# A change to a kernel

A Trainium2 kernel in raw Bass. Each change is traced through the code before it is run; then its result is given, and at the end why.

## The inputs

From the reference program:

~~~python
D_MODEL = 1024
BATCH = 1
SEQ = 512
DEPTH = 1
CHUNK = 64
N_MEM = 256
D_MIX = D_MODEL
D_RNN = D_MIX // 2
D_ATT = D_MIX - D_RNN
N_RNN_BLOCKS = 8
RNN_BLOCK = D_RNN // N_RNN_BLOCKS
CONV_WIDTH = 4
RG_LRU_C = 8.0
N_ATT_HEADS = 8
ATT_HEAD_DIM = D_ATT // N_ATT_HEADS
LEFT_CHUNKS = 8
BAND = (LEFT_CHUNKS + 1) * CHUNK
REL_CLIP = 128
N_XHEADS = 4
XHEAD_DIM = D_MODEL // N_XHEADS
N_GROUPS = 4
EXPERTS_PER_GROUP = 8
N_EXPERTS = N_GROUPS * EXPERTS_PER_GROUP
TOP_K = 2
D_EXPERT = D_MODEL // 2
MOE_BLOCK = 128
D_IN_PROJ = 2 * D_RNN + 3 * D_ATT
EPS = 1e-6
NEG_INF = -1e30
DEPTH_2 = 2
GRID_W = 64
D_MIX_2 = D_MODEL
GROUP_W = D_MIX_2 // 4
HEAD_DIM = 64
CONV_A_WIDTH = 31
GQA_HEADS = GROUP_W // HEAD_DIM
GQA_KV_HEADS = 2
CHUNK_2 = 128
SGU_GROUPS = GROUP_W // HEAD_DIM
SGU_GROUP_DIM = GROUP_W // SGU_GROUPS
MLA_HEADS = GROUP_W // HEAD_DIM
MLA_Q_LORA = 3 * D_MODEL // 16
MLA_KV_LORA = D_MODEL // 8
MLA_NOPE = 64
MLA_ROPE = 32
MLA_V = GROUP_W // MLA_HEADS
Q_BLOCK = 128
def setup_inputs(seed=0):
    out = dict(first_inputs(seed))
    for name, value in second_inputs(seed + 1).items():
        if name != "x":
            out[name + "_2"] = value
    return out
def setup_inputs(seed=0):
    import zlib
    import numpy as np
    out = dict(_drawn_inputs(seed))
    spreads = {}
    factors = {'rnn_ba': 5.763,
     'rnn_bx': 4.884,
     'gn_rnn_w': 2.887,
     'gn_att_w': 2.697,
     'ln2_w': 8.0,
     'mem_norm_w': 5.959,
     'router_group_b': 4.363,
     'router_expert_b': 5.729,
     'final_norm_w': 2.753,
     'conv_a_b_2': 8.0,
     'ln_a_g_2': 8.0,
     'ln_a_b_2': 8.0,
     'qk_norm_q_2': 8.0,
     'qk_norm_k_2': 8.0,
     'sgu_ln_g_2': 8.0,
     'sgu_ln_b_2': 8.0,
     'sgu_b_2': 8.0,
     'mla_q_norm_2': 8.0,
     'mla_kv_norm_2': 8.0,
     'ffn_conv_b_2': 6.622}
    for name, (base, spread) in spreads.items():
        noise = np.random.default_rng([zlib.crc32(name.encode()), seed]).standard_normal(out[name].shape)
        drawn = base * np.exp(spread * noise) if base else spread * noise
        out[name] = jnp.asarray(drawn.astype(out[name].dtype))
    for name, factor in factors.items():
        out[name] = (out[name] * factor).astype(out[name].dtype)
    return out
~~~

## The kernel

This version passes the check below. Parts that the changes do not touch are left out, as marked.

~~~python
from contextlib import ExitStack
import numpy as np
import concourse.bass as bass
from concourse import mybir
F32 = mybir.dt.float32
F32R = mybir.dt.float32r
U32 = mybir.dt.uint32
ALU = mybir.AluOpType
ACT = mybir.ActivationFunctionType
AX = mybir.AxisListType
P = 128
T = 512
TT = T // P
D = 1024
DC = D // P
MEM = 256
HALF = 512
HC = HALF // P
# ... lines 19 to 42 left out
PARTS = ((0, 8), (8, 14), (14, FC))
# ... lines 44 to 50 left out
COLS1 = [("ln1", DC), ("conv_w", CONV * HC), ("conv_b", HC), ("ba", HC), ("bx", HC), ("lam", HC),
         ("gn_rnn", HC), ("gn_att", HC), ("ln2", DC), ("mem", DC), ("ln3", DC), ("final", DC),
         ("lnin_g", DC), ("lnin_b", DC)]
COLS2 = [("ca_w", CONVA * GC), ("ca_b", GC), ("la_g", GC), ("la_b", GC), ("qn", 1), ("kn", 1),
         ("sg_g", GC), ("sg_b", GC), ("mq", 2), ("mkv", 1), ("mix_g", DC), ("mix_b", DC),
         ("fc_w", 3 * 2 * FC), ("fc_b", 2 * FC), ("ffn_g", DC), ("ffn_b", DC)]
C1, N1 = layout(COLS1)
C2, N2 = layout(COLS2)
CONSTS = [("ident", P), ("ones", P), ("lower", P), ("pair", P), ("perm", P), ("perm32", P), ("desc", EPG), ("count", P), ("tok", 2 * TT)]
CK, NK = layout(CONSTS)
A_V, A_XK, A_XV, A_XQ = 16, 24, 32, 40
# ... lines 62 to 67 stand in the diff
    def do(self, ins):
        self.n += 1
        ins.then_inc(self.own, 1)
        self.last = (self.own, self.n)
        return self.last
    def tell(self, ins, sem, base=0):
        self.told[sem.name] = self.told.get(sem.name, 0) + 1
        ins.then_inc(sem, 1)
        self.last = (sem, base + self.told[sem.name])
        return self.last
    def wait(self, step=None):
        sem, n = step or self.last
        self.eng.wait_ge(sem, n)
def build(nc, A, out):
    with ExitStack() as ctx:
        def sb(name, shape, dt=F32):
            return ctx.enter_context(nc.sbuf_tensor(name, shape, dt))
        def sem(name):
            return ctx.enter_context(nc.semaphore(name))
        bank = [ctx.enter_context(nc.psum_tensor(f"bank{i}", [P, T], F32)) for i in range(8)]
        with ExitStack() as places:
# ... lines 89 to 91 left out
            WHL = [place(f"split_weights{i}", [P, 2, 8, 256]) for i in range(2)]
# ... lines 93 to 99 left out
        S = sb("S", [P, FC, T])
        H = sb("H", [P, DC, T])
        MKV = sb("MKV", [P, 8, T])
        QKVG = sb("QKVG", [P, 16, T])
        X = sb("X", [P, DC, T])
# ... lines 105 to 110 left out
        stats = sb("stats", [P, 4, 32])
# ... lines 112 to 122 left out
        KM = MKV[:, 0:4, :].rearrange("p a (b m) -> p (a b) m", m=MEM)
        VM = MKV[:, 4:8, :].rearrange("p (a b) n -> p a (b n)", a=2)
        XR, XC, RG, IG, AD = (S[:, 4 * i:4 * i + 4, :] for i in range(5))
        MT = AUX[:, 0:4, :].rearrange("p a (b m) -> p (a b) m", m=MEM)
        MLO, MHI = (AUXR[:, 4 * i:4 * i + 4, :].rearrange("p a (b m) -> p (a b) m", m=MEM) for i in range(2))
        MSQ = S[:, 16:20, :].rearrange("p a (b m) -> p (a b) m", m=MEM)
        MSUM, MRSTD = S[:, 20, 0:MEM], S[:, 21, 0:MEM]
        LN1, HN = [S[:, c, :] for c in range(DC)], S[:, 8:16, :]
        BIAS = H[:, :, :]
        MIX, MIXL = AUXR[:, 0:8, :], [SP[:, c, :] for c in (16, 17, 18, 19, 4, 5, 6, 7)]
        add_base = {2 * DC: 10, 3 * DC: 16}
        s_const = sem("const_landed")
        s_x = [sem(f"x_or_y_landed{i}") for i in range(4)]
        s_mem = sem("mem_landed")
        s_gates = sem("gate_weights_landed")
        s_biasd = sem("bias_dma")
        s_bias = sem("bias_and_iota_ready")
# ... lines 140 to 152 stand in the diff
        ext = sb("ext", [P, NEXT])
        ext_dram = nc.dram_tensor("ext_scratch", (HEADS, NEXT), F32).ap()
        ext_copies = nc.dram_tensor("ext_copies", (P, HEADS, NEXT), F32).ap()
        att_cfg = []
        def halves(j, t):
            return [(2 * j + i, slice(64 * i, 64 * i + 64), slice(t * P, (t + 1) * P)) for i in range(2)]
        pairs = []
        for j in range(HEADS // 2):
            for t in range(TT):
                keys = (t + 1) * P
                pairs.append(dict(
                    j=j, t=t, keys=keys,
                    scores=[(Q[r, j, tt], K[r, j, 0:keys]) for h, r, tt in halves(j, t)],
                    bias=[H[:, h, T - keys:T] for h, r, tt in halves(j, t)],
                    values=[(r, lambda kt, h=h: V[:, kt, h * 64:(h + 1) * 64]) for h, r, tt in halves(j, t)]))
        att_cfg.append(dict(pairs=pairs, depth=1, sems=att, dest=lambda c: S[:, 12 + c, :]))
        units = []
        QX = QKVG[:, 0:8, :]
        for h in range(XHEADS):
            for t in range(TT):
                units.append(dict(
                    scores=[(QX[:, 2 * h + c, t * P:(t + 1) * P], KM[:, 2 * h + c, :]) for c in range(2)],
                    keys=MEM, t=t, bias=None, pt=h % 2,
                    values=[(5 + c, slice(0, P), lambda kt, f=(2 * h + c) * P: VM[:, kt, f:f + P]) for c in range(2)],
                    out=[(2 * h, 5), (2 * h + 1, 6)] if t == TT - 1 else []))
        att_cfg.append(dict(units=units, sems=att, base=(HEADS * TT, HEADS // 2), dest=lambda c: XH[:, c, :], scale=float(D // XHEADS) ** -0.5))
        SS = S[:, 0:4, :]
# ... lines 180 to 200 left out
        def rt(*dims):
# ... lines 202 to 204 left out
            half, at = divmod(rt_at[0], T)
# ... lines 206 to 240 left out
        def as_f32(a):
            return a.bitcast(F32)
# ... lines 243 to 269 left out
        def moe_sync(sp):
            sp.wait_ge(wl_done, UA)
# ... lines 272 to 295 left out
        def moe_gpsimd(pool, st):
# ... lines 297 to 302 left out
            def gather(i, index):
                pool.indirect_dma_start(XB[i], None, rows_dram, bass.IndirectOffsetOnAxis(index, 0), bounds_check=T - 1, oob_is_err=False).then_inc(xb_landed[i], 16)
# ... lines 305 to 317 left out
        def moe_tensor(pe):
# ... lines 319 to 361 left out
            def down(i, s, first, to=2):
                for k in range(HC):
                    for h in range(2):
                        half = h if first else 1 - h
# ... lines 366 to 454 left out
        def moe_vector(dve, st):
# ... lines 456 to 493 left out
            step(dve.tensor_tensor(flat_tok, flat_hots, const("tok", 2 * TT)[:, :, None].to_broadcast([P, 2 * TT, EXPERTS]), ALU.mult))
            dve.wait_ge(routed, 2)
            before = bank[6][:, 0:TT * EXPERTS].rearrange("p (t n) -> p t n", n=EXPERTS)
# ... lines 497 to 550 left out
                step(dve.tensor_tensor(tok_more, hot_more, const("tok", 2 * TT)[:, :, None].to_broadcast([P, 2 * TT, 16]), ALU.mult))
# ... lines 552 to 555 left out
            def build(i, tok):
                return dve.tensor_scalar(SPREAD[i], IOTA, tok, None, ALU.is_equal).then_inc(c_built, 1)
            def y_low(p, of=2):
                r, other = slice(SLOT * p, SLOT * p + SLOT), slice(SLOT * (1 - p), SLOT * (1 - p) + SLOT)
                dve.tensor_tensor(YL[r, 0:512], bank[of][r, :], as_f32(YH[r, 0:512]), ALU.subtract)
                return dve.tensor_tensor(YL[r, 512:1024], bank[of][other, :], as_f32(YH[r, 512:1024]), ALU.subtract).then_inc(ys_laid, 1)
# ... lines 562 to 647 left out
        def moe_scalar(act, st):
# ... lines 649 to 663 left out
            def lay_x(i):
                act.activation(XBT[i], bank[4][:, :].rearrange("p (c s) -> p c s", s=SLOT), ACT.Copy).then_inc(x_laid, 1)
            def gate():
                act.activation(SG, bank[6][SLOT:P, :], ACT.Silu).then_inc(sg_done, 1)
            def lay_product(i):
                act.activation(AT[i], bank[5][:, 0:256].rearrange("p (c s) -> p c s", s=SLOT), ACT.Copy).then_inc(a_laid, 1)
            def lay_y(p, of=2):
                r, other = slice(SLOT * p, SLOT * p + SLOT), slice(SLOT * (1 - p), SLOT * (1 - p) + SLOT)
                act.activation(YH[r, 0:512], bank[of][r, :], ACT.Copy)
                act.activation(YH[r, 512:1024], bank[of][other, :], ACT.Copy).then_inc(ys_laid, 1)
# ... lines 674 to 680 left out
            for b in range(EXPERTS):
# ... lines 682 to 685 left out
                if b == EXPERTS - 1:
                    for g in range(UA, UA + 2):
                        act.dma_start(raw_half(g).rearrange("p k n -> p (k n)"), unit_source(g)).then_inc(half_landed[g % 2], 16)
# ... lines 689 to 742 left out
        SUM = sum_sq
# ... lines 744 to 758 left out
        g_sq, g_stat, g_rstd, g_n, g_turned, g_rot = (sem(f"gqa_{n}") for n in ("squared", "stat", "rstd", "normed", "turned", "rotated"))
        m_sq, m_stat, m_rstd, m_n, m_turned, m_rot = (sem(f"mla_{n}") for n in ("squared", "stat", "rstd", "normed", "turned", "rotated"))
        mix_done, oc_done, oa_done, mix_high, mix_low = sem("sgu_mixed"), sem("o_c_done"), sem("o_a_done"), sem("mix_high"), sem("mix_low")
        r_done, r_free = sem("layer_res_done"), sem("layer_res_added")
        half_landed = [sem(f"half_slot_landed{i}") for i in range(2)]
        wh_done, wl_done, xh_done = sem("weights_high"), sem("weights_low"), sem("x_high")
        xl_done, ph_done, pl_done = sem("x_low"), sem("product_high"), sem("product_low")
        f_done, f_free, f_silu, f_act = sem("up_tiles"), sem("up_tiles_convolved"), sem("silu_ready"), sem("ffn_product")
        latt = {k: sem(f"{k}_layer") for k in ("scored", "shifted", "expd", "normed", "turned", "laid", "summed", "att_out", "att_low")}
# ... lines 768 to 785 left out
        for p, (lo, hi) in enumerate(PARTS):
# ... lines 787 to 801 left out
        a_used += [(sem_, base + 2 * u + 2) for sem_, base in ((res_done, 0), (tile_done, A_XQ), (res_done, DC)) for u in range(4)]
        assert len(a_used) == UA
        def unit_used(g):
            l, kind, a, b = units[g]
            if kind == "stage":
                return a_used[g]
            if kind == "in":
                return t_done, tile_no(l, IN_UNITS[a][-1]) + 1
            if kind == "out":
                return r_done, l * NR_DONE + 2 * a + 2
            n = g - UA - l * NU - NF
            if kind == "up":
                return f_done, l * 2 * FC + 2 * ups.index(n) + 2
            return r_done, l * NR_DONE + DC + 2 * downs.index(n) + 2
# ... lines 816 to 821 left out
        def unit_source(g):
# ... lines 823 to 831 left out
            lo, hi = PARTS[a]
            return A["ffn_w_down"][l, :, 4 * lo * 256 + b * (hi - lo) * 256:4 * lo * 256 + (b + 1) * (hi - lo) * 256]
        def raw_half(g):
            return ring[0][:, 4 * (g % 2):4 * (g % 2) + 4, :].rearrange("p a (b n) -> p (a b) n", n=256)[:, 0:k_chunks(g), :]
# ... lines 836 to 852 left out
        l_cfg = dict(pairs=l_pairs, depth=2, sems=latt, dest=lambda c: XH[:, att_chunk[c], :], low=True)
        def layer_sync(sp):
# ... lines 855 to 858 left out
            for l in range(L2):
# ... lines 860 to 867 left out
                for g in range(4):
                    src = A["sgu_b"][l, g:g + 1, :]
                    sp.dma_start(sgb[64 * (g % 2):64 * (g % 2) + 64, g // 2, :], src.to_broadcast([64, P])).then_inc(s_small, 16)
                for g in range(UA + l * NU, UA + (l + 1) * NU):
                    if g >= UA + 2:
                        sp.wait_ge(wl_done, g - 1)
                        sp.dma_start(raw_half(g).rearrange("p k n -> p (k n)"), unit_source(g)).then_inc(half_landed[g % 2], 16)
            for c in range(0, DC, 2):
                sp.wait_ge(ln_ready, (2 * L2 - 1) * DC + c + 2)
                sp.dma_start(out.rearrange("(k p) t -> p k t", p=P)[:, c:c + 2, :], X[:, c:c + 2, :]).then_inc(s_out, 16)
            sp.wait_ge(s_out, 16 * DC // 2)
        def layer_gpsimd(pool, st):
            for l in range(L2):
# ... lines 881 to 892 left out
                for kv in range(2):
                    half = 1 - kv
                    pool.dma_start(K2[64 * half:64 * half + 64, kv, :], KG[64 * kv:64 * kv + 64, :]).then_inc(keys_landed, 16)
# ... lines 896 to 904 left out
        def layer_tensor(pe):
            pe.wait_ge(s_tab, 16)
            for l in range(L2):
# ... lines 908 to 921 left out
                def in_unit(a):
                    g = UA + l * NU + a
                    pe.wait_ge(wl_done, g + 1)
# ... lines 925 to 975 left out
                for half, name in enumerate(("vf0", "vf1")):
                    acc = free_tile(name)
                    for t in range(2):
                        tok = slice((2 * half + t) * P, (2 * half + t + 1) * P)
# ... lines 980 to 1029 left out
                for m in range(N_OUT):
                    g = UA + l * NU + N_IN + m
                    pe.wait_ge(wl_done, g + 1)
# ... lines 1033 to 1054 left out
                def layernorm(use, a, b, last_add):
# ... lines 1056 to 1059 left out
                    pe.matmul(acc[:, :], ones, X[:, DC - 1, :], start=False, stop=True).then_inc(ln_stat, 1)
# ... lines 1061 to 1066 left out
                for n, (kind, a, b) in enumerate(ffn):
                    g = UA + l * NU + NF + n
                    ks = k_chunks(g)
                    pe.wait_ge(wl_done, g + 1)
# ... lines 1071 to 1103 left out
        def unit_low(dve, st, g):
            ks, nc_ = k_chunks(g), unit_cols(g)
            w = WHL[g % 2]
            dve.wait_ge(wh_done, g + 1)
            st.tell(dve.tensor_tensor(w[:, 1, 0:ks, 0:nc_], raw_half(g)[:, :, 0:nc_], as_f32(w[:, 0, 0:ks, 0:nc_]), ALU.subtract), wl_done)
        def unit_high(act, st, g):
            ks, nc_ = k_chunks(g), unit_cols(g)
            act.wait_ge(half_landed[g % 2], 16 * (g // 2 + 1))
            if g >= 2:
                act.wait_ge(*unit_used(g - 2))
            st.tell(act.activation(WHL[g % 2][:, 0, 0:ks, 0:nc_], raw_half(g)[:, :, 0:nc_], ACT.Copy), wh_done)
# ... lines 1115 to 1120 left out
        def layer_vector(dve, st):
# ... lines 1122 to 1139 left out
            def normed(use, a, b, g, low=None, bias=None):
# ... lines 1141 to 1158 left out
            for l in range(L2):
# ... lines 1160 to 1169 left out
                def conv(a, b):
                    for n in range(a, b):
                        i = order[n]
                        for c in range(GC):
                            o = i - CONVA // 2
                            w = col2(l, "ca_w", i * GC + c)
                            lo, hi = max(0, -o), T - max(0, o)
# ... lines 1177 to 1272 left out
                def convolve(j, m):
# ... lines 1274 to 1276 left out
                    src, dst = bank[n % 4], QKVG[:, b, :]
# ... lines 1278 to 1313 left out
        def layer_scalar(act, st):
# ... lines 1315 to 1319 left out
            def normed(use, a, b, unit, split=True):
# ... lines 1321 to 1323 left out
                st.do(act.activation(rstd[:, :], rstd[:, :], ACT.Ln, bias=eps[:, 1:2])); st.wait()
                st.tell(act.activation(rstd[:, :], rstd[:, :], ACT.Exp, scale=-0.5), ln_rstd)
                def bias(c):
# ... lines 1327 to 1344 left out
            for l in range(L2):
                g0 = UA + l * NU
                act.wait_ge(s_small, 16 * 9 * (l + 1))
                def evac(name, *parts, func=ACT.Copy):
                    act.wait_ge(t_done, tile_no(l, name) + 1)
                    for i, (dst, rows) in enumerate(parts):
                        ins = act.activation(dst, tile_bank(l, name)[rows, :], func)
                        st.tell(ins, t_free) if i == len(parts) - 1 else st.do(ins)
# ... lines 1353 to 1378 left out
                def roots(stat, done, before, rs, scales, banks):
                    for i, (r, s, b) in enumerate(zip(rs, scales, banks)):
                        act.wait_ge(stat, before + i + 1)
# ... lines 1382 to 1390 left out
                def small_mean2(sems, a, r):
                    act.wait_ge(sems["stat"], 2 * l + 1)
                    st.tell(act.activation(r, bank[a][:, :], ACT.Square, scale=1.0 / GW), sems["mean2"])
                def small_root(sems, r, k=None):
# ... lines 1395 to 1400 left out
                    st.tell(act.activation(r, r, ACT.Exp, scale=-0.5), sems["rstd"])
# ... lines 1402 to 1479 left out
        def _(sp):
            for i in range(4):
                sp.dma_start(X[:, 2 * i:2 * i + 2, :].rearrange("p a t -> p (a t)"), A["xT"][:, 2 * T * i:2 * T * (i + 1)]).then_inc(s_x[i], 16)
            sp.dma_start(konst[:, :], A["konst"]).then_inc(s_const, 16)
            sp.dma_start(cols[:, :], A["cols"]).then_inc(s_const, 16)
            for g in range(UA):
                if g >= 2:
                    sp.wait_ge(wl_done, g - 1)
                sp.dma_start(raw_half(g).rearrange("p k n -> p (k n)"), unit_source(g)).then_inc(half_landed[g % 2], 16)
# ... lines 1489 to 1493 left out
                if g == 28:
                    sp.wait_ge(att["scored"], 48)
                    load_expert(sp, EWD[0], "expert_down_w", 0, d_landed[0])
                    sp.wait_ge(att["summed"], 48)
# ... lines 1498 to 1503 left out
        def _(pool):
# ... lines 1505 to 1508 left out
            for g, w in enumerate(("rnn_wa", "rnn_wx")):
                for half in range(2):
                    pool.dma_start(gatew[64 * half:64 * half + 64, g, :, 64 * half:64 * half + 64],
                                   A[w].rearrange("(c h) i o -> h i c o", h=2)[half]).then_inc(s_gates, 16)
# ... lines 1513 to 1519 left out
            pool.wait_ge(tile_done, 4)
            pool.dma_start(ext_copies, bass.AP(ext_dram.tensor, 0, [[0, P], [NEXT, HEADS], [1, NEXT]])).then_inc(s_biasd, 16)
            pool.wait_ge(s_biasd, 48)
            pool.wait_ge(tile_done, A_XK)
# ... lines 1524 to 1528 left out
        def pe_pairs(pe, cfg, l, first=None, fill=None):
            s, pairs = cfg["sems"], cfg["pairs"]
            before, outs = 2 * len(pairs) * l, len(pairs) // TT * l
            for step in range(len(pairs) + 2):
                p = step
                if p < len(pairs):
                    x = pairs[p]
                    if first:
                        first("scores", p)
                    for i, (q, k) in enumerate(x["scores"]):
                        if p >= cfg["depth"]:
                            pe.wait_ge(s["shifted"], before + 2 * (p - cfg["depth"]) + i + 1)
                        pe.matmul(bank[2 * (p % cfg["depth"]) + i][:, 0:x["keys"]], q, k, start=True, stop=True).then_inc(s["scored"], 1)
                p = step - 2
                if 0 <= p:
                    x = pairs[p]
                    t = slice(x["t"] * P, (x["t"] + 1) * P)
                    if first:
                        first("values", p)
                    pe.wait_ge(s["laid"], before + 2 * p + 2)
                    if x["t"] == 0 and x["j"] >= 2:
                        pe.wait_ge(s["att_out"], outs + x["j"] - 1)
                        if "low" in cfg:
                            pe.wait_ge(s["att_low"], outs + x["j"] - 1)
                    last = x["keys"] // P - 1
                    for kt in range(last + 1):
                        for i, (r, v) in enumerate(x["values"]):
                            mm = pe.matmul(bank[7 - x["j"] % 2][r, t], v(kt), PT[:, i, kt, t], start=(kt == 0), stop=(kt == last))
                            if kt == last:
                                mm.then_inc(s["summed"], 1)
                if fill:
                    fill(step)
                p = step - 1
                if 0 <= p < len(pairs):
                    x = pairs[p]
                    if first:
                        first("turn", p)
                    for i in range(2):
                        u = 2 * p + i
                        pe.wait_ge(s["normed"], before + u + 1)
                        if p:
                            pe.wait_ge(s["laid"], before + u - 1)
                        for kt in range(x["keys"] // P):
                            mm = pe.transpose(bank[4 + i][:, kt * P:(kt + 1) * P], SS[:, u % 4, kt * P:(kt + 1) * P], ident)
                        mm.then_inc(s["turned"], 1)
        def dve_pairs(dve, st, cfg, l, inside=None, low=None):
            s = cfg["sems"]
            before, outs = 2 * len(cfg["pairs"]) * l, len(cfg["pairs"]) // TT * l
            def out_low(j):
                dve.wait_ge(s["att_out"], outs + j + 1)
                dst, high = low(j)
                st.tell(dve.tensor_tensor(dst, bank[7 - j % 2][:, :], high, ALU.subtract), s["att_low"])
            for p, x in enumerate(cfg["pairs"]):
                n = x["keys"]
                for i in range(2):
                    u = 2 * p + i
                    dve.wait_ge(s["scored"], before + u + 1)
                    if p >= 2:
# ... lines 1587 to 1595 stand in the diff
                for i in range(2):
                    u = 2 * p + i
                    dve.wait_ge(s["expd"], before + u + 1)
                    st.do(dve.reciprocal(stats[:, 2, u:u + 1], stats[:, 1, u:u + 1]))
                    st.wait()
                    st.tell(dve.tensor_scalar(SS[:, u % 4, 0:n], SS[:, u % 4, 0:n], stats[:, 2, u:u + 1], None, ALU.mult), s["normed"])
                if inside:
                    inside(p)
                if low and p >= TT + 2 and (p - 2) % TT == 0:
                    out_low((p - 2) // TT - 1)
            if low:
                out_low(len(cfg["pairs"]) // TT - 1)
        def act_pairs(act, st, cfg, l, inside=None):
            s, pairs = cfg["sems"], cfg["pairs"]
            before = 2 * len(pairs) * l
            for step in range(len(pairs) + 2):
                p = step
                if p < len(pairs):
# ... lines 1614 to 1622 stand in the diff
                    n = x["keys"]
                    for i in range(2):
                        u = 2 * p + i
                        act.wait_ge(s["turned"], before + u + 1)
                        if p >= TT:
                            act.wait_ge(s["summed"], before + u - 2 * TT + 1)
                        st.tell(act.activation(PT[:, i, 0:n // P, x["t"] * P:(x["t"] + 1) * P],
                                               bank[4 + i][:, 0:n].rearrange("p (k t) -> p k t", t=P), ACT.Copy), s["laid"])
                p = step - 2
                if 0 <= p and pairs[p]["t"] == TT - 1:
                    act.wait_ge(s["summed"], before + 2 * p + 2)
                    j = pairs[p]["j"]
                    st.tell(act.activation(cfg["dest"](j), bank[7 - j % 2][:, :], ACT.Copy), s["att_out"])
                if inside and step < len(pairs):
# ... lines 1637 to 1642 left out
        def pe_attention(pe, cfg, fill):
            s, units = cfg["sems"], cfg["units"]
            before, outs = cfg["base"]
            for step in range(len(units) + 3):
                fill(step)
                u = step
                if u < len(units):
                    x = units[u]
                    if u >= 3:
                        pe.wait_ge(s["shifted"], before + u - 2)
                    for i, (q, k) in enumerate(x["scores"]):
                        mm = pe.matmul(bank[u % 3][:, 0:x["keys"]], q, k, start=(i == 0), stop=(i == len(x["scores"]) - 1))
                    mm.then_inc(s["scored"], 1)
                u = step - 2
                if 0 <= u < len(units):
                    x = units[u]
                    pe.wait_ge(s["normed"], before + u + 1)
                    if u >= 2:
                        pe.wait_ge(s["laid"], before + u - 1)
                    for kt in range(x["keys"] // P):
                        mm = pe.transpose(bank[3 + u % 2][:, kt * P:(kt + 1) * P], SS[:, u % 3, kt * P:(kt + 1) * P], ident)
                    mm.then_inc(s["turned"], 1)
                for u in cross_values(step):
                    x = units[u]
                    t = slice(x["t"] * P, (x["t"] + 1) * P)
                    pe.wait_ge(s["laid"], before + u + 1)
# ... lines 1669 to 1674 left out
                    mm.then_inc(s["summed"], 1)
        def dve_attention(dve, st, cfg, fill):
            s, units = cfg["sems"], cfg["units"]
            before, outs = cfg["base"]
            def out_low(h):
                for c, b in units[TT * h + TT - 1]["out"]:
                    dve.wait_ge(s["att_out"], outs + c + 1)
                    st.tell(dve.tensor_tensor(SP[:, 12 + c, :], bank[b][:, :], as_f32(XH[:, c, :]), ALU.subtract), cross_low)
            for step in range(len(units) + 1):
                fill(step)
                u = step
                if u < len(units):
                    x = units[u]
                    n = x["keys"]
                    dve.wait_ge(s["scored"], before + u + 1)
                    if u >= 3:
                        dve.wait_ge(s["turned"], before + u - 2)
                    if x["bias"]:
                        aux, h = x["bias"]
                        st.tell(dve.tensor_tensor(SS[:, u % 3, 0:n], bank[u % 3][:, 0:n], aux[:, h, T - n:T], ALU.add), s["shifted"])
                        st.wait()
                        st.tell(dve.tensor_reduce(stats[:, 0, u:u + 1], SS[:, u % 3, 0:n], AX.X, ALU.max, negate=True), s["shifted_max"])
                    else:
                        st.tell(dve.tensor_scalar(SS[:, u % 3, 0:n], bank[u % 3][:, 0:n], RS2_SCORE[:, x["t"]:x["t"] + 1], None, ALU.mult, ALU.min,
                                                  accum_out=stats[:, 0, u:u + 1]), s["shifted"])
                u = step - 1
                if 0 <= u:
                    n = units[u]["keys"]
                    dve.wait_ge(s["expd"], before + u + 1)
                    st.do(dve.reciprocal(stats[:, 2, u:u + 1], stats[:, 1, u:u + 1]))
                    st.wait()
                    st.tell(dve.tensor_scalar(SS[:, u % 3, 0:n], SS[:, u % 3, 0:n], stats[:, 2, u:u + 1], None, ALU.mult), s["normed"])
# ... lines 1707 to 1709 left out
        def act_attention(act, st, cfg, fill):
            s, units = cfg["sems"], cfg["units"]
            before, outs = cfg["base"]
            for step in range(len(units) + 3):
                fill(step)
                u = step
                if u < len(units):
                    x = units[u]
                    n = x["keys"]
                    act.wait_ge(s["shifted_max"] if x["bias"] else s["shifted"], before + u + 1)
                    st.tell(act.activation(SS[:, u % 3, 0:n], SS[:, u % 3, 0:n], ACT.Exp, bias=stats[:, 0, u:u + 1],
                                           scale=1.0 if x["bias"] else -1.0, accum_out=stats[:, 1, u:u + 1]), s["expd"])
                u = step - 2
                if 0 <= u < len(units):
                    x = units[u]
                    n = x["keys"]
                    act.wait_ge(s["turned"], before + u + 1)
                    if u >= 2 * TT:
                        act.wait_ge(s["summed"], before + u - 2 * TT + 1)
# ... lines 1729 to 1731 left out
                if 0 <= u and units[u]["out"]:
                    act.wait_ge(s["summed"], before + u + 1)
# ... lines 1734 to 1736 left out
        def _(pe):
            def split_unit(g, n0, done, free, count, n=T, before=None, order=tuple(range(DC)), together=False):
                pe.wait_ge(wl_done, g + 1)
# ... lines 1740 to 1745 left out
                hi, lo = count
# ... lines 1747 to 1761 left out
            def token_unit(g, n0, tt, hi, lo):
                pe.wait_ge(wl_done, g + 1)
                w = WHL[g % 2]
                for t in range(tt):
                    if n0 + t >= 4:
                        pe.wait_ge(tile_free, n0 + t - 3)
                    tok = slice(t * P, (t + 1) * P)
                    for k in range(DC):
                        for q, (u, x) in enumerate(((0, hi(k)), (0, lo(k)), (1, hi(k)))):
                            mm = pe.matmul(bank[(n0 + t) % 4][:, 0:256], x[:, tok], w[:, u, k, :], start=(k == 0 and q == 0), stop=(k == DC - 1 and q == 2))
                    mm.then_inc(tile_done, 1)
            pe.wait_ge(s_const, 32)
            def rms(name, parts, acc=bank[7]):
                for i, (sem_, n, x) in enumerate(parts):
                    pe.wait_ge(sem_, n)
                    mm = pe.matmul(acc[:, :], ones, x, start=(i == 0), stop=(i == len(parts) - 1))
                mm.then_inc(a_stat, 1)
            rms("ln1", ((a_add, 5, LN1[0]), (a_sq, 7, LN1[6]), (a_sq, 8, LN1[7])))
            xin = (lambda k: XH[:, k, :], lambda k: XL[:, k, :])
            tiles = lambda n: dict(n0=n, done=tile_done, free=tile_free)
            split_unit(0, **tiles(0), count=xin, before=lambda k: pe.wait_ge(a_lo, k + 1), together=True)
# ... lines 1783 to 1785 left out
            pe.matmul(bank[4][:, 0:MEM], ones, MSUM, start=True, stop=True).then_inc(mem_stat, 1)
# ... lines 1787 to 1794 left out
            pe.wait_ge(s_gates, 64)
            gates(0)
            split_unit(3, **tiles(6), count=xin)
            gates(1)
            gates(2)
            split_unit(4, **tiles(8), count=xin)
            gates(3)
            for g in range(5, 8):
                split_unit(g, **tiles(2 * g), count=xin)
            token_unit(8, A_V, TT, *xin)
# ... lines 1805 to 1828 stand in the diff
            mixed = (lambda k: MIX[:, k, :], lambda k: MIXL[k])
            split_unit(18, **res(0), count=mixed, before=lambda k: pe.wait_ge(a_lo, DC + k + 1), together=True)
            for u in range(1, 4):
                split_unit(18 + u, **res(2 * u), count=mixed)
            xq = (lambda k: XH[:, k, :], lambda k: SP[:, 8 + k, :])
            def token_squares(parts):
                for sem_, n, x in parts:
                    pe.wait_ge(sem_, n)
                for t in range(TT):
                    for i, (sem_, n, x) in enumerate(parts):
# ... lines 1839 to 1841 left out
            split_unit(22, **tiles(A_XQ), count=xq, before=lambda k: pe.wait_ge(a_lo, 2 * DC + k + 1), together=True)
            token_squares(((a_add, 16, SUM), (a_sq, 24, square[1])))
            for u in range(1, 3):
                split_unit(22 + u, **tiles(A_XQ + 2 * u), count=xq)
            pe.wait_ge(tile_free, A_XQ + 6)
            def last_queries(step):
                if step == 2:
                    split_unit(25, **tiles(A_XQ + 6), count=xq)
                    pe.wait_ge(tile_free, A_XQ + DC)
            pe_attention(pe, att_cfg[1], last_queries)
            xo = (lambda k: XH[:, k, :], lambda k: SP[:, 12 + k, :])
            split_unit(26, **res(8), count=xo, before=lambda k: pe.wait_ge(cross_low, k + 1), together=True)
# ... lines 1854 to 1863 left out
            token_squares(((a_add, 22, SUM), (a_sq, 32, square[1])))
# ... lines 1865 to 1868 left out
        def _(dve):
# ... lines 1870 to 1888 left out
            def normed_split(stat, before, chunks, src, w, dst, lo, order=None):
                def low(c):
                    dve.wait_ge(a_hi, before + c + 1)
# ... lines 1892 to 1902 left out
            def conv(c):
                dve.wait_ge(tile_free, c + 1)
# ... lines 1905 to 1925 left out
            st.do(dve.tensor_tensor(sm(5), sm(1), sm(5), ALU.subtract)); st.wait()
# ... lines 1927 to 1932 left out
            unit_low(dve, st, 4)
# ... lines 1934 to 1936 left out
            unit_low(dve, st, 5)
            for c in range(HC):
# ... lines 1939 to 1941 left out
            st.tell(dve.tensor_tensor(MLO, MT, as_f32(MHI), ALU.subtract), side_dve)
            unit_low(dve, st, 6)
            for c in range(HC):
# ... lines 1945 to 1947 left out
                if c == 1:
                    unit_low(dve, st, 7)
            unit_low(dve, st, 8)
# ... lines 1951 to 1957 left out
            unit_low(dve, st, 9)
            scan(2)
            scan(3)
            unit_low(dve, st, 10)
            unit_low(dve, st, 11)
            def add_squares(base, m, n):
                dve.wait_ge(a_sq, base + m + 1)
                if m > 1:
                    st.wait()
                st.tell(dve.tensor_tensor(SUM, square[0] if m == 1 else SUM, square[m % 2], ALU.add), a_add)
            dve.wait_ge(s_biasd, 32)
            for m in range(1, HC):
                add_squares(DC, m, HC)
            unit_low(dve, st, 12)
            unit_low(dve, st, 13)
# ... lines 1973 to 1984 stand in the diff
                    add_squares(DC + HC, 2, HC)
            dve_pairs(dve, st, att_cfg[0], 0, inside)
            unit_low(dve, st, 19)
            for c in range(HC):
                dve.wait_ge(a_hi, DC + c + 1)
                st.tell(dve.tensor_tensor(MIXL[c], G[:, c, :], as_f32(MIX[:, c, :]), ALU.subtract), a_lo)
            normed_split(2, DC + HC, HC, lambda c: S[:, 12 + c, :], lambda c: col("gn_att", c), lambda c: S[:, 12 + c, :],
                         lambda c: (MIXL[4 + c], as_f32(MIX[:, 4 + c, :])))
            def x_low(c):
                dve.wait_ge(a_hi, 2 * DC + c + 1)
                st.tell(dve.scalar_tensor_tensor(SP[:, 8 + c, :], X[:, c, :], col("ln2", c), as_f32(XH[:, c, :]), ALU.mult, ALU.subtract), a_lo)
            def residual(first, base, g, split=False):
                for m in range(DC):
                    dve.wait_ge(res_done, first + m + 1)
                    st.tell(dve.tensor_tensor(X[:, m, :], X[:, m, :], bank[(first + m) % 4][:, :], ALU.add), res_free)
                    if split and m:
                        x_low(m - 1)
                    if m % 2 and m < 6 and g + m // 2 < UA:
                        unit_low(dve, st, g + m // 2)
                    if 1 <= m < DC - 1:
                        dve.wait_ge(a_sq, base + m + 1)
                        if m > 1:
                            dve.wait_ge(a_add, add_base[base] + m - 1)
                        st.tell(dve.tensor_tensor(SUM, square[0] if m == 1 else SUM, square[m % 2], ALU.add), a_add)
            residual(0, 2 * DC, 20, split=True)
            x_low(DC - 1)
            for g in range(23, 26):
                unit_low(dve, st, g)
                if g == 24:
                    dve.wait_ge(a_rstd, 4)
                    st.tell(dve.tensor_scalar(RS2_SCORE, RS2, -att_cfg[1]["scale"], None, ALU.mult), side_dve)
                    st.wait()
            def last_queries(step):
                if step == 3:
                    unit_low(dve, st, 26)
                    unit_low(dve, st, 27)
            dve_attention(dve, st, att_cfg[1], last_queries)
# ... lines 2022 to 2024 left out
        def _(act):
# ... lines 2026 to 2033 left out
            def root(stat, chunks, acc=bank[7], r=rstd[:, :], n=T, counted=a_stat, done=a_rstd):
                act.wait_ge(counted, stat + 1)
                st.do(act.activation(r, acc[:, 0:n], ACT.Ln, scale=1.0 / (chunks * P), bias=eps[:, 0:1])); st.wait()
                st.tell(act.activation(r, r, ACT.Exp, scale=-0.5), done)
# ... lines 2038 to 2044 left out
            def evac(dst, src, func=ACT.Copy, scale=1.0, b=None):
                act.wait_ge(tile_done, n[0] + 1)
                st.tell(act.activation(dst, src(bank[n[0] % 4 if b is None else b]), func, scale=scale), tile_free)
                n[0] += 1
            full = lambda b: b[:, :]
            half = lambda b: b[:, 0:256]
# ... lines 2051 to 2062 left out
            st.tell(act.activation(sm(1), sm(0), ACT.Exp, scale=-1.0), side_act); st.wait()
# ... lines 2064 to 2072 left out
            for c in range(2):
                evac(G[:, c, :], full, ACT.Gelu_apprx_tanh)
            for c in range(2):
                gate(c)
            unit_high(act, st, 5)
            for c in range(2, 4):
                evac(G[:, c, :], full, ACT.Gelu_apprx_tanh)
            for c in range(2, 4):
                gate(c)
            unit_high(act, st, 6)
            act.wait_ge(side_dve, 2 + DC)
            st.tell(act.activation(MHI, MT, ACT.Copy), side_act)
            for c in range(2):
                evac(Q[:, c, :], full, scale=HD ** -0.5)
            act.wait_ge(side_dve, 2)
            for c in range(HC):
                st.tell(act.activation(AD[:, c, :], RG[:, c, :], ACT.Exp, scale=small[:, 32 + c:33 + c]), ia_done)
                st.tell(act.activation(RG[:, c, :], RG[:, c, :], ACT.Tanh, scale=small[:, 28 + c:29 + c]), ia_done)
            unit_high(act, st, 7)
            for c in range(2, 4):
                evac(Q[:, c, :], full, scale=HD ** -0.5)
            unit_high(act, st, 8)
            for c in range(HC):
                act.wait_ge(y_rnn, c + 1)
                st.tell(act.activation(RG[:, c, :], RG[:, c, :], ACT.Sqrt, bias=eps[:, 2:3]), nh_done)
            log_exp(act)
            for c in range(2):
                evac(K[:, c, :], full)
            unit_high(act, st, 9)
            for c in range(2, 4):
                evac(K[:, c, :], full)
            for u in range(2):
                for t in range(TT):
                    if t == TT - 1:
                        unit_high(act, st, 10 + u)
                    evac(V[:, t, u * 256:u * 256 + 256], half)
            for c in range(HC):
                act.wait_ge(y_rnn, HC + c + 1)
# ... lines 2111 to 2128 stand in the diff
                    if c == 2:
                        act.wait_ge(a_add, 9)
                    st.tell(act.activation(square[c % 2], S[:, 12 + c, :], ACT.Square), a_sq)
            act_pairs(act, st, att_cfg[0], 0, inside)
            act.wait_ge(a_add, 9)
            st.wait()
            st.tell(act.activation(square[1], S[:, 15, :], ACT.Square), a_sq)
            for c in range(HC):
                high(DC + c + 1, MIX[:, c, :], G[:, c, :])
            root(2, HC)
            for c in range(HC):
                high(DC + HC + c + 1, MIX[:, 4 + c, :], S[:, 12 + c, :])
            def squares(first, base, m):
                if m >= 2:
                    act.wait_ge(a_add, add_base[base] + max(1, m - 2))
                act.wait_ge(res_free, first + m + 1)
                st.tell(act.activation(square[m % 2], X[:, m, :], ACT.Square), a_sq)
            for m in range(DC):
                if m % 2 == 0 and m:
                    unit_high(act, st, 19 + m // 2)
                act.wait_ge(res_free, m + 1)
                st.tell(act.activation(XH[:, m, :], X[:, m, :], ACT.Identity, scale=col("ln2", m)), a_hi)
                squares(0, 2 * DC, m)
            for u in range(3):
                unit_high(act, st, 23 + u)
                for c in range(2 * u, 2 * u + 2):
                    evac(QX[:, c, :], full)
                if u == 0:
                    root(3, DC, bank[7], RS2, TT)
            def last_queries(step):
                if step == 2:
                    unit_high(act, st, 26)
                    for c in range(6, 8):
                        evac(QX[:, c, :], full)
                    unit_high(act, st, 27)
            act_attention(act, st, att_cfg[1], last_queries)
            for m in range(DC):
                if m % 2 == 0 and 0 < m < 6:
                    unit_high(act, st, 27 + m // 2)
# ... lines 2168 to 2175 left out
def layouts(i):
# ... lines 2177 to 2213 left out
    half = [d for d in range(P)]
# ... lines 2215 to 2236 left out
        cut = []
# ... lines 2238 to 2243 left out
        return rows(np.concatenate(cut, axis=1))
# ... lines 2245 to 2264 left out
def kernel(**inputs):
# ... lines 2266 to 2271 left out
    for name, a in layouts(inputs).items():
        a = _np.ascontiguousarray(a)
        arrays[f"in_{name}"] = a
        A[name] = nc.dram_tensor(f"in_{name}", a.shape, _mybir.dt.from_np(a.dtype), kind="ExternalInput").ap()
# ... lines 2276 to 2279 left out
~~~

## The check

Each version is built for the chip and then run in the instruction-level simulator with its race detector on. The run must end, and the outputs must be finite and agree with the reference within bounds. A version can fail by a data race, a semaphore race, a deadlock, NaN or inf, wrong values, a read of memory that it has not written, or a refusal by the build. The simulator fills memory that was never written with NaN and refuses most reads of bytes that still belong to an earlier tile. The race detector takes semaphore waits and drains, with what follows from them, as order. Queue order serves between TensorE's matmuls and transposes, except in the row-tile case below; on another engine it does not order a compute instruction's write after an earlier compute instruction's read, whatever the distance. It also counts as data races, when nothing orders them, two engines on one PSUM bank and 32-partition quadrant, reads included; two matmuls from different row tiles of one tiling mode into one bank and quadrant; and two Pool instructions in which different Q7 cores both read or both write the same 16 partitions, the cores being counted from each operand's start partition. A wait on an engine's compute instruction covers its earlier compute instructions. Most reads of SBUF or PSUM bytes last written under another tensor's name are refused, padding included.

## Change 1, to the kernel above

~~~diff
--- before.py
+++ after.py
@@ -62,6 +62,7 @@
 A_UNITS = (("w_in", 10), ("xk_w", 4), ("xv_w", 4), ("w_out", 4), ("xq_w", 4), ("xo_w", 4))
 UA = sum(n for _, n in A_UNITS)
 GATE_BANKS = ((5, 6), (4, 7))
+MEM_STEPS = (0, 1, 3, 4, 5, 7, 8, 9, 11, 12, 13, 15)
 class Steps:
     def __init__(self, eng, own):
         self.eng, self.own, self.n, self.last, self.told = eng, own, 0, None, {}
@@ -140,13 +141,14 @@
         act_own, dve_own, pool_own = sem("act_steps"), sem("dve_steps"), sem("pool_steps")
         tile_done, tile_free = sem("tile_done"), sem("tile_free")
         a_sq, a_add, a_stat, a_rstd = sem("x_squares"), sem("x_squares_added"), sem("x_stat"), sem("x_rstd")
+        mem_high = sem("memory_weights_first_half_high")
         a_hn, a_hi, a_lo = sem("x_normed"), sem("x_normed_high"), sem("x_normed_low")
         side_act, side_dve, mem_stat = sem("mem_and_lambda_act"), sem("mem_and_lambda_dve"), sem("mem_stat")
         cross_low, in_ready = sem("cross_low"), sem("ln_in_ready")
         xc_done, gate_done, gate_free = sem("conv_done"), sem("gates_done"), sem("gates_free")
         y_rnn = sem("y_rnn")
         rg_done, ia_done, nh_done = sem("r_i_done"), sem("decay_done"), sem("root_done")
-        att = {k: sem(k) for k in ("scored", "shifted", "shifted_max", "expd", "normed", "turned", "laid", "summed", "att_out")}
+        att = {k: sem(k) for k in ("scored", "shifted", "expd", "normed", "turned", "laid", "summed", "att_out")}
         res_done, res_free = sem("res_done"), sem("res_free")
         gatew = sb("gatew", [P, 2, HC, P])
         NEXT = P + T - 1
@@ -1587,9 +1589,8 @@
                         dve.wait_ge(s["turned"], before + u - 3)
                     src = bank[2 * (p % cfg["depth"]) + i][:, 0:n]
                     if x["bias"]:
-                        st.tell(dve.tensor_tensor(SS[:, u % 4, 0:n], src, x["bias"][i], ALU.add), s["shifted"])
-                        st.wait()
-                        st.tell(dve.tensor_reduce(stats[:, 0, u:u + 1], SS[:, u % 4, 0:n], AX.X, ALU.max, negate=True), s["shifted_max"])
+                        st.tell(dve.tensor_tensor_reduce(SS[:, u % 4, 0:n], src, x["bias"][i], -1.0, 3e38, ALU.add, ALU.min,
+                                                         stats[:, 0, u:u + 1]), s["shifted"])
                     else:
                         st.tell(dve.tensor_scalar(SS[:, u % 4, 0:n], src, -x["scale"], None, ALU.mult, ALU.min,
                                                   accum_out=stats[:, 0, u:u + 1]), s["shifted"])
@@ -1614,9 +1615,9 @@
                     n = pairs[p]["keys"]
                     for i in range(2):
                         u = 2 * p + i
-                        act.wait_ge(s["shifted_max"] if pairs[p]["bias"] else s["shifted"], before + u + 1)
+                        act.wait_ge(s["shifted"], before + u + 1)
                         st.tell(act.activation(SS[:, u % 4, 0:n], SS[:, u % 4, 0:n], ACT.Exp, bias=stats[:, 0, u:u + 1],
-                                               scale=1.0 if pairs[p]["bias"] else -1.0, accum_out=stats[:, 1, u:u + 1]), s["expd"])
+                                               scale=-1.0, accum_out=stats[:, 1, u:u + 1]), s["expd"])
                 p = step - 1
                 if 0 <= p < len(pairs):
                     x = pairs[p]
@@ -1805,24 +1806,29 @@
             token_unit(9, A_V + TT, TT, *xin)
             mem_in = (lambda k: MHI[:, k, :], lambda k: MLO[:, k, :])
             pe.wait_ge(side_dve, 11)
-            for u in range(4):
+            for u in range(2):
                 split_unit(10 + u, **tiles(A_XK + 2 * u), count=mem_in, n=MEM)
-                if u == 1:
-                    rms("gn_rnn", ((a_add, 8, SUM),))
-            pe.wait_ge(tile_free, A_XV - 2)
-            def memory_values(p):
-                if p % 2 and p < 2 * DC:
-                    n = p // 2
-                    g = 14 + n // 2
+            rms("gn_rnn", ((a_add, 8, SUM),))
+            pe.wait_ge(tile_free, A_XK + 2)
+            def memory_tiles(p):
+                if p in MEM_STEPS:
+                    n = MEM_STEPS.index(p)
+                    g = 12 + n // 2
                     pe.wait_ge(wl_done, g + 1)
-                    pe.wait_ge(tile_free, A_XV + n - 1)
+                    pe.wait_ge(tile_free, A_XK + 4 + n - 1)
                     tok = slice((n % 2) * P, (n % 2 + 1) * P)
                     hi, lo = mem_in
+                    if n < 4:
+                        for k in range(DC):
+                            for q, (u, x) in enumerate(((0, hi(k)), (0, lo(k)), (1, hi(k)))):
+                                mm = pe.matmul(bank[2 + n % 2][:, 0:MEM], WHL[g % 2][:, u, k, tok], x, start=(k == 0 and q == 0), stop=(k == DC - 1 and q == 2))
+                        mm.then_inc(tile_done, 1)
+                        return
                     for k in range(DC):
                         for q, (u, x) in enumerate(((0, hi(k)), (0, lo(k)), (1, hi(k)))):
                             mm = pe.matmul(bank[2 + n % 2][:, 0:256], x[:, tok], WHL[g % 2][:, u, k, :], start=(k == 0 and q == 0), stop=(k == DC - 1 and q == 2))
                     mm.then_inc(tile_done, 1)
-            pe_pairs(pe, att_cfg[0], 0, fill=memory_values)
+            pe_pairs(pe, att_cfg[0], 0, fill=memory_tiles)
             pe.wait_ge(tile_free, A_XQ)
             rms("gn_att", ((a_add, 10, SUM), (a_sq, 16, square[1])))
             res = lambda n: dict(n0=n, done=res_done, free=res_free)
@@ -1973,12 +1979,22 @@
             dve.wait_ge(a_rstd, 2)
             for c in range(HC):
                 st.tell(dve.scalar_tensor_tensor(G[:, c, :], G[:, c, :], col("gn_rnn", c), rstd[:, :], ALU.mult, ALU.mult), a_hn)
-            unit_low(dve, st, 14)
-            unit_low(dve, st, 15)
             dve.wait_ge(s_bias, 1)
             def inside(p):
-                if p in (4, 8, 12):
-                    unit_low(dve, st, 15 + p // 4)
+                if p - 2 in MEM_STEPS[1::2]:
+                    g = 14 + MEM_STEPS.index(p - 2) // 2
+                    w = WHL[g % 2]
+                    dve.wait_ge(wh_done, g + 1)
+                    st.wait()
+                    st.tell(dve.tensor_tensor(w[:, 1, DC // 2:DC, 0:256], raw_half(g)[:, DC // 2:DC, 0:256],
+                                              as_f32(w[:, 0, DC // 2:DC, 0:256]), ALU.subtract), wl_done)
+                if p - 1 in MEM_STEPS[1::2]:
+                    j = MEM_STEPS.index(p - 1) // 2
+                    g = 14 + j
+                    w = WHL[g % 2]
+                    dve.wait_ge(mem_high, j + 1)
+                    st.do(dve.tensor_tensor(w[:, 1, 0:DC // 2, 0:256], raw_half(g)[:, 0:DC // 2, 0:256],
+                                            as_f32(w[:, 0, 0:DC // 2, 0:256]), ALU.subtract))
                 if p == 10:
                     add_squares(DC + HC, 1, HC)
                 if p == 14:
@@ -2111,18 +2127,27 @@
                 if c >= 2:
                     act.wait_ge(a_add, 5 + c - 1)
                 st.tell(act.activation(square[c % 2], G[:, c, :], ACT.Square), a_sq)
-            for u in range(4):
+            for u in range(2):
                 unit_high(act, st, 12 + u)
                 for c in range(2 * u, 2 * u + 2):
                     evac(KM[:, c, :], half)
-                if u == 1:
-                    root(1, HC)
+            root(1, HC)
             def inside(p):
-                if p % 2:
-                    m = p // 2
-                    evac(VM[:, m % 2, (m // 2) * 256:(m // 2 + 1) * 256], half, b=2 + m % 2)
-                    if m % 2:
-                        unit_high(act, st, 16 + m // 2)
+                if p in MEM_STEPS:
+                    n = MEM_STEPS.index(p)
+                    m = n - 4
+                    evac(KM[:, 4 + n, :] if n < 4 else VM[:, m % 2, (m // 2) * 256:(m // 2 + 1) * 256], half, b=2 + n % 2)
+                    if p == MEM_STEPS[-1]:
+                        unit_high(act, st, 14 + n // 2)
+                    elif n % 2:
+                        g = 14 + n // 2
+                        act.wait_ge(half_landed[g % 2], 16 * (g // 2 + 1))
+                        act.wait_ge(*unit_used(g - 2))
+                        st.tell(act.activation(WHL[g % 2][:, 0, 0:DC // 2, 0:256], raw_half(g)[:, 0:DC // 2, 0:256], ACT.Copy), mem_high)
+                if p - 1 in MEM_STEPS[1::2]:
+                    g = 14 + MEM_STEPS.index(p - 1) // 2
+                    st.wait()
+                    st.tell(act.activation(WHL[g % 2][:, 0, DC // 2:DC, 0:256], raw_half(g)[:, DC // 2:DC, 0:256], ACT.Copy), wh_done)
                 if p in (5, 9, 13):
                     c = (p - 5) // 4
                     act.wait_ge(att["att_out"], c + 1)
~~~

### Trace

1. Hunks in order.
- `MEM_STEPS` holds 12 step numbers; `[1::2]` gives 1, 4, 7, 9, 12, 15.
- Semaphore `mem_high` is added and `shifted_max` leaves `att`.
- `dve_pairs`: one `tensor_tensor_reduce` replaces add plus negated max, writing `SS` and `stats[:, 0, u]`.
- `act_pairs`: it waits on `shifted` only, with Exp scale -1.0.
- PE: units 10 and 11 stay before the pairs; units 12 to 17 (tiles 28 to 39, banks 2 and 3) go into `fill`.
- DVE: lows of 14 to 18 move into `inside` as two halves.
- ACT: KM chunks 4 to 7 and highs of 14 to 19 move into `inside`, the highs of 14 to 18 in halves.

2. Does the softmax keep its value? The operands are out, in0, in1, scale -1.0, start 3e38, ADD, MIN, accumulator. Read that way, `SS` = -(score+bias) and `stats[:, 0, u]` = min(-s) = -max(s). ACT computes exp(-1.0*SS + stats) = exp(s - max). A mask near -1e30 becomes +1e30, below 3e38, and its exponential is 0. The builder's definition of the call is not printed. The bias-free branch already stored a negated score and used -1.0, so the constant scale fits it too.

3. Operand legality: `src` is PSUM and `x["bias"][i]` is an H slice in SBUF, so only one tensor input is in PSUM, the limit the Trainium skill's PSUM page gives for VectorE. Output and accumulator are fp32 in SBUF. All start at partition 0.

4. Removed semaphore: who still names `shifted_max`? `dve_attention` does inside `if x["bias"]`, and `act_attention` in a conditional expression. `units` sets `bias=None`, so neither lookup is evaluated. `latt` never had the key, so layer pairs have no bias.

5. Score hazards: PE overwrites banks 0 and 1 after `shifted` 2(p-1)+i+1, now raised by the one DVE reader. `SS[:, u % 4]` is reused after `turned` u-3 for p>=2. ACT reads `SS` and `stats` after `shifted`, the same instruction that writes both.

6. Before the pairs on PE: units 10 and 11 make tiles 24 to 27 in banks 0 to 3. `pe.wait_ge(tile_free, A_XK + 2)` is 26, so tiles 24 and 25 have left banks 0 and 1, which depth-1 scores use. Bank 7 holds the gn_rnn sum; ACT's `root(1, HC)` reads it before any `laid`, and PE's first value matmul waits for `laid` 2. That orders bank 7.

7. Tiles in the fill:
- n=0, p=0: g=12, `wl_done` 13, `tile_free` 27. Bank 2 last held tile 26, whose evacuation is count 27.
- n=1, p=1: bank 3, tile 27, count 28.
- n=5, p=7: g=14, count 32; its bank held tile 28+3=31, whose evacuation is count 32.
- n=11, p=15: g=17, count 38; the bank held tile 37, count 38.
The final wait for `tile_free` 40 equals 28+12.

8. Shapes: for n<4 the stationary operand is `WHL[g % 2][:, u, k, tok]`, 128 columns chosen by n%2, and the moving one `MHI[:, k, :]` is 256 wide. The result is [128, 256] in `bank[2 + n % 2][:, 0:MEM]`. ACT copies it to `KM[:, 4 + n, :]`: unit 12 gives chunks 4 and 5, unit 13 gives 6 and 7. For n>=4, m=n-4 and g=12+n//2=14+m//2, so token half m%2 and column block m//2 match. The loop variable `u` is rebound but unused afterwards.

9. ACT weight highs:
- p=1, n=1: g=14, half landed, `unit_used(12)`. Unit 12 ends with tile 29, just evacuated. First half, `mem_high` 1.
- p=2: index(1)=1, g=14, second half, `wh_done` 15.
- p=4/5: g=15; p=7/8: g=16; p=9/10: g=17; p=12/13: g=18.
- p=15: g=14+11//2=19, whole.
`inside(16)` is not called, and 19 needs no second half. The entries of `a_used` are partly left out, but tile numbers per unit are unchanged.

10. DVE lows: first halves at p=2, 5, 8, 10, 13 for g=14 to 18 after `mem_high` 1 to 5; second halves at p=3, 6, 9, 11, 14 after `wh_done` g+1. The second-half test stands above the first-half one; could one p hit both? The two step sets share no number, so order within a unit holds. `wl_done` rises once per unit, and `unit_low(dve, st, 19)` follows the pairs.

11. Do the weights come in time? PE first needs g=14 at p=5 (DVE p=3), 15 at p=8 (DVE 6), 16 at p=11 (DVE 9), 17 at p=13 (DVE 11), 18 after the pairs. Units 12 and 13 have their lows before `dve_pairs`. Each is earlier than its use.

12. Circular wait? ACT step p does exp(p), lays p-1 after PE's turn in PE step p, then `inside(p)`. PE's fill(p) precedes that turn, but needs only evacuations from ACT steps below p and lows at least two DVE steps back. DVE `inside(p)` comes after `expd` of p, which ACT issues after its own `inside(p-1)`, so its `mem_high` or `wh_done` is already on the way. Raw g=14 needs `wl_done` 13, and g=16 needs 15 from DVE p=3, ahead of ACT p=7. g=19 needs 18 from DVE p=11. Sync lines 1489 to 1493 are left out, so an extra wait there cannot be traced. No cycle appears.

13. Split-half races: sync overwrites the raw slot of g after `wl_done` g+1. That DVE instruction waited for `wh_done` g+1, covering ACT's reads of both halves, and for its own first half through `st.wait()`. DVE writes the low plane after `mem_high`, whose ACT instruction followed `unit_used(g - 2)`, so PE's reads of g-2 are finished. PE sees both high halves through the same chain. ACT's second half writes chunks 4 to 7 after the earlier use wait.

14. Remaining counts: `root(1, HC)` still follows tiles 24 to 27, and DVE's `a_rstd` 2 wait needs nothing from units 14 or above. Squares at ACT p=5, 9, 13 and adds at DVE p=10, 14 keep their numbers; `a_add` 9 for c=2 comes from DVE p=10, before ACT p=13. MHI and MLO are still read until p=15, and `MIX` is written after `act_pairs`, whose last evacuation waited for tile 39.

15. Weighing: the riskiest new access is the half-by-half refill of `WHL`, closed by `act.wait_ge(*unit_used(g - 2))` with `mem_high` and by the `wh_done` wait plus `st.wait()` before `wl_done`. The remaining doubt is the fused reduction's exact scale and accumulator rule in the builder. The forecast is that this version passes.

Verdict before the run: it passes the check (chance of passing: 84 in 100).

### Result

The version passed the check. It also gave the right result on a Trainium2 chip.

## Why change 1 passed

A near version deadlocked:

~~~text
DeadlockException: Deadlock detected!
simulate(): machine quiescent with 62 timeline(s) still parked — deadlock:
  core 0 I-100: parked on SemWait { wait: SyncWait { sync_type: semaphore, id: 210, ant_name: Some("weights_low"), wait_mode: sem_ge_imm, wait_value: Some(20), wait_reg: None }, receive_overhead_ns: 0 }
  core 0 I-11474: parked on SemWait { wait: SyncWait { sync_type: semaphore, id: 209, ant_name: Some("weights_high"), wait_mode: sem_ge_imm, wait_value: Some(20), wait_reg: None }, receive_overhead_ns: 7 }
[cut]
~~~

From that version to this one:

~~~diff
--- before.py
+++ after.py
@@ -2138,5 +2138,7 @@
                     m = n - 4
                     evac(KM[:, 4 + n, :] if n < 4 else VM[:, m % 2, (m // 2) * 256:(m // 2 + 1) * 256], half, b=2 + n % 2)
-                    if n % 2:
+                    if p == MEM_STEPS[-1]:
+                        unit_high(act, st, 14 + n // 2)
+                    elif n % 2:
                         g = 14 + n // 2
                         act.wait_ge(half_landed[g % 2], 16 * (g // 2 + 1))
~~~

The easiest place to break is the last weight unit of the new half-by-half scheme. ACT converts the first half at an odd index of `MEM_STEPS`. It converts the second half, which increments `wh_done`, one call later under `if p - 1 in MEM_STEPS[1::2]`. The last entry is 15, and `inside` runs only while `step < len(pairs)`, with 16 pairs. So `inside(16)` never comes.

`if p == MEM_STEPS[-1]:` sends unit 19 to `unit_high(act, st, 14 + n // 2)`, with n = 11. That converts the whole unit and raises `weights_high` to 20. DVE's `unit_low(dve, st, 19)` after the pairs then meets its wait.

The near version had only `if n % 2:`, so unit 19 got its first half and no `wh_done`. Its message fits: I-11474 is parked on `weights_high` at 20, likely the wait in `unit_low` for unit 19. I-100 is parked on `weights_low` at 20, likely the sync queue's `sp.wait_ge(wl_done, g - 1)` for g = 21.

The deciding rule comes from the code: every wait value needs its increments, and a step deferred by one call needs that call to exist. Units 14 to 18 have it, since their second halves fall at p = 2, 5, 8, 10 and 13.

The trace in hindsight. The forecast was right. Step 9 decided it: "`inside(16)` is not called, and 19 needs no second half". Step 15 ranked the `WHL` refill as riskiest instead, though its closing lines hold.

Step 1 is false in three places. "units 12 to 17 (tiles 28 to 39, banks 2 and 3) go into `fill`": only 12 and 13 are new there. "lows of 14 to 18 move into `inside`": only 14 and 15 move. "highs of 14 to 19 move into `inside`": only 14 and 15 move.

Step 9 leaned on left-out `a_used` entries, and step 12 on left-out sync lines. Steps 2 and 15 left the fused reduction's semantics open; the passing run settles them for these inputs.

To carry over. When a unit's work is split so that its second part, with the semaphore increment, runs one loop call later, check the last unit: the call after its first part must exist, or the second part with its increment must run in the same call or after the loop.
